# A change to a kernel

A Trainium2 kernel in raw Bass. Each change is traced through the code before it is run; then its result is given, and at the end why.

## The inputs

From the reference program:

~~~python
D_MODEL = 1024
BATCH = 1
SEQ = 1024
DEPTH = 1
DEC_BATCH = 8
DEC_SEQ = 1
PAST_LEN = 8192
PAGE_SIZE = 128
MIX_WIDTH = D_MODEL
SB_WIDTH = MIX_WIDTH // 2
SSM_WIDTH = MIX_WIDTH - SB_WIDTH
SB_HEAD_DIM = 64
SB_HEADS = SB_WIDTH // SB_HEAD_DIM
SB_BIAS_INIT = -8.0
SSM_GROUP = 16
SSM_GROUPS = SSM_WIDTH // SSM_GROUP
SSM_STATE = 64
D_FF = 2816
N_MEM = 256
X_HEADS = 4
X_HEAD_DIM = D_MODEL // X_HEADS
Q_BLOCK = 128
EPS = 1e-6
DT_MIN = 0.001
DT_MAX = 0.1
A_RE_CLIP = -1e-4
kernel_name = 'hymba_stickbreak_s5_macaron_step'
F32 = jnp.float32
~~~

The reference program's inputs, by name, type and shape:

~~~text
x_prompt: float32 [1, 1024, 1024]
x_sample: float32 [8, 1, 1024]
cache_k: float32 [1, 640, 128, 8, 64]
cache_v: float32 [1, 640, 128, 8, 64]
state_ssm_re: float32 [1, 8, 32, 64]
state_ssm_im: float32 [1, 8, 32, 64]
cache_mem_k: float32 [1, 8, 256, 4, 256]
cache_mem_v: float32 [1, 8, 256, 4, 256]
page_table: int32 [8, 64]
mem_prompt: float32 [1, 256, 1024]
g_ffn1: float32 [1, 1024]
w_ffn1_gate: float32 [1, 1024, 2816]
w_ffn1_up: float32 [1, 1024, 2816]
w_ffn1_down: float32 [1, 2816, 1024]
g_mix: float32 [1, 1024]
w_in: float32 [1, 1024, 2048]
sb_bias: float32 [1, 8]
ssm_a_re: float32 [1, 32, 64]
ssm_a_im: float32 [1, 32, 64]
ssm_log_dt: float32 [1, 32]
ssm_b_re: float32 [1, 32, 64, 16]
ssm_b_im: float32 [1, 32, 64, 16]
ssm_c_re: float32 [1, 32, 16, 64]
ssm_c_im: float32 [1, 32, 16, 64]
ssm_d: float32 [1, 512]
w_glu: float32 [1, 512, 512]
b_glu: float32 [1, 512]
g_sb_out: float32 [1, 512]
g_ssm_out: float32 [1, 512]
w_out: float32 [1, 1024, 1024]
g_xattn: float32 [1, 1024]
g_mem: float32 [1, 1024]
w_xq: float32 [1, 1024, 1024]
w_xk: float32 [1, 1024, 1024]
w_xv: float32 [1, 1024, 1024]
w_xo: float32 [1, 1024, 1024]
g_ffn2: float32 [1, 1024]
w_ffn2_gate: float32 [1, 1024, 2816]
w_ffn2_up: float32 [1, 1024, 2816]
w_ffn2_down: float32 [1, 2816, 1024]
g_final: float32 [1024]
~~~

## The kernel

This version passes the check below. Parts that the changes do not touch are left out, as marked.

~~~python
import math
from contextlib import ExitStack
import concourse.bass as bass
from concourse import mybir
from concourse.alu_op_type import AluOpType as ALU
F32 = mybir.dt.float32
F32R = mybir.dt.float32r
I32 = mybir.dt.int32
ACT = mybir.ActivationFunctionType
AX = mybir.AxisListType
ds = bass.ds
P = 128
# ... lines 13 to 16 left out
NT = NP + NS
# ... lines 18 to 26 left out
class Stream:
    def __init__(self, k, name, width=D, more=()):
# ... lines 29 to 31 left out
        self.begun = name in k.landed_ahead
        self.name, self.split_ahead, self.first = name, k.SPLIT_AHEAD.get(name, 0), k.FIRST_SLOT.get(name, 0)
        self.landed = list(k.landed_ahead[name]) if self.begun else []
# ... lines 35 to 39 left out
    def credits_dve(self, dve):
        dve.sem_inc(self.lo_done, self.ring)
    def load(self, eng, n, c, src, shape=None):
        if self.begun and isinstance(n, int) and n < RAW_RING:
# ... lines 44 to 54 left out
    def hi(self, act, n, c, turn, free=None, used=None):
# ... lines 56 to 61 left out
        if free is not None:
            act.wait_ge(free, used)
        act.activation(self.k.whi[(c + self.first) % W_RING][:, 0:self.width], self.slots[s][:, 0:self.width], ACT.Copy).then_inc(self.hi_done, 1)
    def lo(self, dve, n, c):
        dve.wait_ge(self.hi_done, n + 1)
        if isinstance(n, int) and n < self.split_ahead:
            dve.wait_ge(self.k.lo_ahead[self.name], n + 1)
            dve.sem_inc(self.lo_done, 1)
            return
        s = (c + self.first) % W_RING
        dve.tensor_tensor(self.k.wlo[s][:, 0:self.width], self.slots[self.slot(n, c)][:, 0:self.width],
                          self.k.whi[s][:, 0:self.width].bitcast(F32), ALU.subtract).then_inc(self.lo_done, 1)
# ... lines 74 to 90 left out
class Late:
    def __init__(self, k, name, tiles, src, gain, hi, lo, square=None, acc=None, root=None, mean=None, banks=(), blocks=KD,
                 first=1):
        self.k, self.tiles, self.src, self.gain, self.blocks, self.first_sums = k, tiles, src, gain, blocks, first
        self.has_root = root is not None
        self.hi_, self.lo_, self.square_, self.acc, self.root, self.mean_, self.banks = hi, lo, square, acc, root, mean, banks
# ... lines 97 to 106 left out
    def lo(self, v, m):
        t, k, t0, n = self.at(m)
        v.wait_ge(self.hi_done, m + 1)
        v.scalar_tensor_tensor(out=self.lo_[:, k, t0:t0 + n], in0=self.src(k, t0, n), scalar=self.gain(k),
                               in1=self.hi_[:, k, t0:t0 + n].bitcast(F32), op0=ALU.mult, op1=ALU.subtract).then_inc(self.lo_done, 1)
# ... lines 112 to 274 left out
class Project:
    def __init__(self, k, name, count, src, hi, lo, tiles, banks, blocks=KD, late=None, more=(), operand=None, prepared=False):
        self.prepared = prepared
        self.k, self.count, self.src, self.hi_, self.lo_, self.late, self.operand = k, count, src, hi, lo, late, operand
# ... lines 279 to 293 left out
    def credits_dve(self, v):
        self.w.credits_dve(v)
# ... lines 296 to 307 left out
            if not isinstance(n, int) or n + 3 < self.count:
                hi(n + 3, (c + 3) % 6, turn + ((c + 3) // 2 - c // 2))
            if beside:
                beside(n)
        if ahead:
            self.act_ahead(act)
        self.units(act, step)
    def weight_at(self, m):
        at = (0, 6, 12) if self.late.count() > 15 else (0, 3, 6)
        return at.index(m) if m in at else None
    def act_ahead(self, act):
        if not self.late or self.prepared:
            for n in range(3):
                self.w.hi(act, n, n, n // 2 + 1)
            return
        for m in range(self.late.count()):
            if (n := self.weight_at(m)) is not None:
                self.w.hi(act, n, n, n // 2 + 1)
            self.late.hi(act, m)
        if self.late.has_root:
            for t in range(len(self.tiles)):
                self.late.squares(act, t)
            for t in range(len(self.tiles)):
                self.late.roots(act, t)
    def dve_ahead(self, v):
        if not self.late or self.prepared:
            for n in range(3):
                self.w.lo(v, n, n)
            return
        self.w.lo(v, 0, 0)
        later = {self.late.count() - 4: 1, self.late.count() - 1: 2}
        for m in range(self.late.count()):
            self.late.lo(v, m)
            if m in later:
                self.w.lo(v, later[m], later[m])
        if self.late.has_root:
            for t in range(len(self.tiles)):
                self.late.adds(v, t)
    def dve(self, v, drain=None, ahead=True, beside=None):
        T = len(self.tiles)
        def step(n, c, turn):
            if drain:
                for t, (t0, size) in enumerate(self.tiles):
                    if self.late and self.late.has_root and not self.prepared and n == 0:
                        self.late.invert(v, t)
                    v.wait_ge(self.summed, n * T + (t + 1 + W_RING * T))
                    drain(n, c, t, t0, size, self.bank(c, t))
            if not isinstance(n, int) or n + 3 < self.count:
                self.w.lo(v, n + 3, (c + 3) % 6)
            if beside:
                beside(n)
        if ahead:
            self.dve_ahead(v)
        self.units(v, step)
    def pe(self, pe, beside=None):
        T = len(self.tiles)
        pe.sem_inc(self.summed, W_RING * T)
        def step(n, c, turn):
            self.w.ready(pe, n)
            for t, (t0, size) in enumerate(self.tiles):
                pe.wait_ge(self.drained, n * T + (t + 1))
                if self.operand and n == 0:
                    self.operand(pe, t)
                for k in range(self.blocks):
                    if self.late and not self.prepared and n == 0:
                        self.late.operand(pe, t, k)
                    i = three_passes(pe, self.k.ps[self.bank(c, t)][:, 0:size],
                                     self.k.whi[(c + self.w.first) % 3][:, k * P:(k + 1) * P],
                                     self.k.wlo[(c + self.w.first) % 3][:, k * P:(k + 1) * P],
                                     self.hi_[:, k, t0:t0 + size], self.lo_[:, k, t0:t0 + size], k == 0,
                                     k == self.blocks - 1)
                i.then_inc(self.summed, 1)
                if self.late and self.late.has_root and not self.prepared and n == self.late.first_sums:
                    self.late.sums(pe, t)
            if beside:
                beside(n)
        self.units(pe, step)
class Timetable:
    PER_GROUP = 12
    TICKS = 132
# ... lines 388 to 394 stand in the diff
    OWN = COLUMNS = VALUES + V_TICKS
    STORE = OWN + 1
    ROOM = (26, 22, 19, 29, 26, 29, 19, 29, 12, 19, 19, 19)
    def chunks(self, t):
        b, at = divmod(t, self.PERIOD)
        if b >= self.SCORED_HERE:
            return range(0)
        room = [self.ROOM[(b * self.PERIOD + x) % self.PER_GROUP] for x in range(self.PERIOD)]
        return range(b * self.CHUNKS + self.CHUNKS * sum(room[:at]) // sum(room),
                     b * self.CHUNKS + self.CHUNKS * sum(room[:at + 1]) // sum(room))
    def sample(self, t, after):
        b, rest = divmod(t - after + 1, self.PERIOD)
        return b - 1 if rest == 0 and 1 <= b <= self.SCORED_HERE else None
    def quads(self, t):
        b, at = divmod(t - self.VALUES - (self.PERIOD - 1), self.PERIOD)
        if not (0 <= b < self.WEIGHED_HERE and at < self.V_TICKS):
            return range(0)
        return range(b * self.QUADS + at * self.QUADS // self.V_TICKS,
                     b * self.QUADS + (at + 1) * self.QUADS // self.V_TICKS)
    def weighed(self, t, after):
        b = self.sample(t, after)
        return None if b is None or b >= self.WEIGHED_HERE else b
    def quads_before(self, t):
        return sum(len(self.quads(x)) for x in range(t))
class Decode:
    PAGES = 64
    KC = 2
    KR = 4
    VR = 8
    def __init__(self, k, name):
        self.k, a = k, k.a
        self.keys = a["cache_k"].rearrange("g p n -> p g n")
        self.values = a["cache_v"].rearrange("g p n -> p g n")
        self.kt = k.at(f"{name}_kt", [P, self.KR, self.KC * 512])
        self.vt = k.at(f"{name}_vt", [P, self.VR, 512])
        self.q = k.at(f"{name}_q", [P, 512])
        self.z = k.at(f"{name}_z", [P, 512])
        self.zb = k.at(f"{name}_zb", [P, 512])
        self.e = k.at(f"{name}_e", [P, 512])
        self.w = k.at(f"{name}_w", [P, 512])
        self.mask = k.at(f"{name}_mask", [P, 512])
        self.own = k.at(f"{name}_own", [P, 512])
        self.later_sb = self.own
        self.tri = k.at(f"{name}_tri", [P, P])
        self.bias = k.at(f"{name}_bias", [P, NS])
        self.pages = k.at(f"{name}_pages", [1, NS * self.PAGES], I32)
        self.tables_in = k.sem(f"{name}_tables_in")
        self.consts = k.sem(f"{name}_consts")
        self.q_in = k.sem(f"{name}_q_in")
        self.k_in = [k.sem(f"{name}_k_in{r}") for r in range(self.KR)]
        self.v_in = [k.sem(f"{name}_v_in{r}") for r in range(self.VR)]
        self.k_times_q = k.sem(f"{name}_k_times_q")
        self.scored = k.sem(f"{name}_scored")
        self.biased = k.sem(f"{name}_biased")
        self.kept = k.sem(f"{name}_kept")
        self.softplus_done = k.sem(f"{name}_softplus")
        self.sums = k.sem(f"{name}_sums")
        self.later = k.sem(f"{name}_later")
        self.within = k.sem(f"{name}_within")
        self.logw = k.sem(f"{name}_logw")
        self.weighted = k.sem(f"{name}_w_done")
        self.v_used = k.sem(f"{name}_v_used")
        self.own_done = k.sem(f"{name}_own_done")
        self.columns_done = k.sem(f"{name}_columns")
        self.stored = k.sem(f"{name}_stored")
    def load_tables(self, sp):
        sp.dma_start(self.pages[:, :], self.k.a["page_table"].rearrange("b g -> (b g)").rearrange("(a n) -> a n", a=1)).then_inc(self.tables_in, 16)
        sp.dma_start(self.bias[:, :], self.k.a["sb_bias"].rearrange("(a n) -> a n", a=1).to_broadcast([P, NS])).then_inc(self.tables_in, 16)
        sp.wait_ge(self.tables_in, 32)
    def load_k(self, sp, n):
        b, c = divmod(n, 32)
        if n >= self.KR:
            sp.wait_ge(self.scored, n - self.KR + 1)
        if c == 0:
            if b:
                sp.wait_ge(self.k_times_q, n)
            sp.dma_start(self.q[:, :], self.k.qs_dram[b:b + 1, :].to_broadcast([P, 512])).then_inc(self.q_in, 16)
        for j in range(self.KC):
            at = b * self.PAGES + c * self.KC + j
            page = sp.value_load(self.pages[0:1, at:at + 1], min_val=0, max_val=639)
# ... lines 475 to 567 left out
    def store(self, act, b):
        act.wait_ge(self.columns_done, b + 1)
        act.activation(self.k.osT[:, :, b:b + 1], self.k.ps[6][:, 0:4].rearrange("p (k a) -> p k a", a=1),
                       ACT.Copy).then_inc(self.stored, 1)
# ... lines 572 to 702 left out
class Values:
# ... lines 704 to 759 left out
    def store(self, act, b):
        act.wait_ge(self.columns_done, b + 1)
        act.activation(self.k.osT[:, :, self.FIRST + b:self.FIRST + b + 1],
                       self.k.ps[self.BANKS[b]][:, 0:4].rearrange("p (k a) -> p k a", a=1), ACT.Copy).then_inc(self.stored, 1)
class Kernel:
# ... lines 765 to 780 left out
    def persistent(self):
# ... lines 782 to 829 left out
        self.rows_out = self.sem("rows_out")
# ... lines 831 to 839 left out
    def samples_ahead(self):
# ... lines 841 to 918 left out
        with nc.Block() as block:
            @block.sync
            def _(sp):
# ... lines 922 to 935 left out
                for b, dst in enumerate((self.qs_dram, o["k_sample"], o["v_sample"], self.us_dram)):
                    sp.wait_ge(q["rows_sb"], b + 1)
                    sp.dma_start(dst, proj[:, b * 512:(b + 1) * 512]).then_inc(self.rows_out, 16)
# ... lines 939 to 1074 left out
            def _(v):
# ... lines 1076 to 1082 left out
                def tsc(out, x, s1, s2, op0, op1=None):
                    step(v.tensor_scalar(out, x, s1, s2, op0, op1) if op1 is not None else v.tensor_scalar(out, x, s1, None, op0))
# ... lines 1085 to 1175 left out
                def turn_more(n):
# ... lines 1177 to 1181 left out
                    if 2 * n < P:
# ... lines 1183 to 1185 left out
                        turn_by[:] = [nxt, turn_by[2], nxt] if cur is turn_by_start else [nxt, turn_by[2], turn_by[1]]
# ... lines 1187 to 1376 left out
                for c in range(8):
                    n = IN0 + c
                    if c == 4:
                        pe.wait_ge(q["p_scaled"], 2 * KD)
                    pe.wait_ge(landed[n % RING], 16 * (n // RING + 1))
                    for k in range(KD):
                        r = 32 * (k % 4)
                        i = mm(ps[BANKS_IN[c // 2]][r:r + 32, c % 2 * CH:(c % 2 + 1) * CH], hT[:, 1, k], wide_view(n)[:, k], start=k < 4, stop=k >= 4)
                    i.then_inc(q["used"], 1)
                    if c % 2 and c > 1:
                        out_rows(c // 2 - 1)
                out_rows(3)
    def ffn1(self):
        nc, a, ps = self.nc, self.a, self.ps
        self.cursor = self.arena
        name, tiles, gate, up, down = "ffn", PROMPT_TILES, a["w_ffn1_gate"], a["w_ffn1_up"], a["w_ffn1_down"]
        T, N, GROUPS, DOWNS, DR = 2, NP, FF // 256, 2 * KD, 2
        plan = Timetable()
        hhi, hlo = self.hhi, self.hlo
        self.cursor += 2 * 4 * KD * N
        ghi = self.at(f"{name}_ghi", [P, 2, N], F32R)
        glo = self.at(f"{name}_glo", [P, 2, N], F32R)
        sg = self.at(f"{name}_silu", [P, T, 512])
        gt = self.at(f"{name}_g", [P, T, 512])
        GATE, UP = (0, 1), (2, 3)
        DOWN = (4, 5, 2, 3, 0, 1, 4, 5, 2, 3, 0, 1, 2, 3, 4, 5)
        last_down = lambda bank: max(m for m in range(DOWNS) if DOWN[m] == bank)
        d = Decode(self, name)
        w = Stream(self, name)
        gate_ps = self.sem(f"{name}_gate_ps")
        up_ps = self.sem(f"{name}_up_ps")
        silu = self.sem(f"{name}_silu")
        g_done = self.sem(f"{name}_g_done")
        g_hi = self.sem(f"{name}_g_hi")
        g_lo = self.sem(f"{name}_g_lo")
        down_ps = self.sem(f"{name}_down_ps")
        drained = self.sem(f"{name}_drained")
        units = [("gate", 0, 0)]
        for i in range(GROUPS):
            units += [("up", i, 0), ("gate", i, 1), ("up", i, 1)]
            if i < GROUPS - 1:
                units += [("gate", i + 1, 0)]
            units += [("down", i, 0), ("down", i, 1)]
        number = {u: n for n, u in enumerate(units)}
        def weight_unit(n):
            kind, i, f = units[n]
            if kind == "down":
                return down.rearrange("(b p) n -> p b n", p=P)[:, i * 2 + f:i * 2 + f + 1, :], 1
            return (gate if kind == "gate" else up).rearrange("(k p) n -> p k n", p=P)[:, :, (i * 2 + f) * P:(i * 2 + f + 1) * P], 8
        def split_in(t):
            i, at = divmod(t, plan.PER_GROUP)
            n = {0: 2, 1: 3, 2: 4, 4: 5, 6: 6, 8: 7}.get(at)
            return [] if n is None or i * 6 + n >= len(units) else [i * 6 + n]
        def freed(n):
            kind, i, f = units[n - 3]
            if kind == "down":
                return down_ps, i * DOWNS + DOWNS + 1
            return (gate_ps if kind == "gate" else up_ps), i * (2 * T) + (f + 1) * T
        ticks = range(plan.TICKS)
        with nc.Block() as block:
            @block.sync
            def _(sp):
                def load(n):
                    if n < len(units):
                        src, parts = weight_unit(n)
                        w.load(sp, n, n % 6, src, parts)
                load(0)
                load(1)
                sp.wait_ge(self.rows_out, 64)
                d.load_tables(sp)
                load(2)
                load(3)
                for n in range(d.KR):
                    d.load_k(sp, n)
                for t in ticks:
                    for n in split_in(t):
                        load(n + RAW_RING)
                    for n in plan.chunks(t):
                        if n + d.KR < plan.SCORED_HERE * plan.CHUNKS:
                            d.load_k(sp, n + d.KR)
                w.next_stage(sp, len(units), "in")
            @block.gpsimd
# ... lines 1459 to 1465 stand in the diff
                        begun = n + 1
            @block.scalar
            def _(act):
                act.sem_inc(silu, T)
                w.hi(act, 0, 0, 1)
                w.hi(act, 1, 1, 1)
                def hi(n):
                    w.hi(act, n, n % 6, n // 2 + 1, *(freed(n) if n >= 3 else (None, None)))
                def silu_tile(i, f, t):
                    act.wait_ge(gate_ps, i * (2 * T) + (f * T + t + 1))
                    act.wait_ge(g_done, i * (2 * T) + (f * T + t + 1))
                    act.activation(sg[:, t], ps[GATE[t]], ACT.Silu).then_inc(silu, 1)
                def g_hi_tile(i, f, t):
                    act.wait_ge(g_done, i * (2 * T) + (f * T + t + 1 + T))
                    act.wait_ge(down_ps, i * DOWNS + 1)
                    act.activation(ghi[:, f, t * 512:(t + 1) * 512], gt[:, t], ACT.Copy).then_inc(g_hi, 1)
                def beside(t):
                    if (b := plan.sample(t, plan.KEEP)) is not None:
# ... lines 1484 to 1495 stand in the diff
                        g_hi_tile(i, 1, at - 6)
                    for n in split_in(t):
                        hi(n)
                    if at in (3, 4):
                        silu_tile(i, 1, at - 3)
                    elif at in (7, 8) and i + 1 < GROUPS:
                        silu_tile(i + 1, 0, at - 7)
                    beside(t)
                for t in range(plan.TICKS, plan.TICKS + plan.PERIOD):
                    beside(t)
                act.wait_ge(self.weights_kept, 16 * (plan.SCORED_HERE - plan.WEIGHED_HERE))
            @block.vector
            def _(v):
                w.credits_dve(v)
# ... lines 1510 to 1517 stand in the diff
                    v.wait_ge(g_lo, i * (2 * T) + (f * T + t + 1))
                    v.tensor_tensor(gt[:, t], sg[:, t], ps[UP[t]], ALU.mult).then_inc(g_done, 1)
                def g_lo_tile(i, f, t):
                    v.wait_ge(g_hi, i * (2 * T) + (f * T + t + 1))
                    part = slice(t * 512, (t + 1) * 512)
                    v.tensor_tensor(glo[:, f, part], gt[:, t], ghi[:, f, part].bitcast(F32), ALU.subtract).then_inc(g_lo, 1)
                def beside(t):
                    if (b := plan.sample(t, plan.SOFT)) is not None:
                        d.softplus(v, b)
                    if (b := plan.sample(t, plan.LATER)) is not None:
                        d.later_pages(v, b)
                    if (b := plan.sample(t, plan.LOGW)) is not None:
                        d.log_weights(v, b)
                    if (b := plan.weighed(t, plan.OWN)) is not None:
                        d.own_heads(v, b)
                def drain(i, m):
                    tile, k = divmod(m, KD)
                    x = self.xT[:, k, tile * 512:(tile + 1) * 512]
                    v.wait_ge(down_ps, i * DOWNS + (m + 2))
                    v.scalar_tensor_tensor(out=x, in0=ps[DOWN[m]], scalar=0.5, in1=x, op0=ALU.mult,
                                           op1=ALU.add).then_inc(drained, 1)
                for t in ticks:
                    i, at = divmod(t, plan.PER_GROUP)
                    chunks = iter(plan.chunks(t))
                    tiles_down = iter(range(4 * (at - 8), 4 * (at - 7)) if at >= 8 else ())
                    def drain_next():
                        m = next(tiles_down, None)
                        if m is not None:
                            drain(i, m)
                    def score_next():
                        n = next(chunks, None)
                        if n is not None:
                            d.score(v, n)
                            drain_next()
                            d.score_heads(v, n)
                            drain_next()
                    if at in (1, 2):
# ... lines 1555 to 1562 stand in the diff
                        g_lo_tile(i, 0, at - 2)
                    elif at in (6, 7):
                        g_lo_tile(i, 1, at - 6)
                    score_next()
                    score_next()
                    for m in tiles_down:
                        drain(i, m)
                    if (b := plan.sample(t, 0)) is not None:
                        d.add_bias(v, b)
                for t in range(plan.TICKS, plan.TICKS + plan.PERIOD):
                    beside(t)
            @block.tensor
            def _(pe):
                pe.sem_inc(down_ps, 1)
                def unit_tile(kind, i, f, t):
                    is_up = kind == "up"
                    n = number[kind, i, f]
                    if t == 0:
                        w.ready(pe, n)
                    pe.wait_ge(g_done if is_up else silu, i * (2 * T) + (f * T + t + 1))
                    bank = (UP if is_up else GATE)[t]
                    if is_up and f == 0 and i:
                        pe.wait_ge(drained, (i - 1) * DOWNS + last_down(bank) + 1)
                    elif not is_up and f == 1 and i:
                        pe.wait_ge(drained, (i - 1) * DOWNS + last_down(bank) + 1)
                    for k in range(KD):
                        last = three_passes(pe, ps[bank], self.whi[n % 3][:, k * P:(k + 1) * P],
                                            self.wlo[n % 3][:, k * P:(k + 1) * P], hhi[:, k, t * 512:(t + 1) * 512],
                                            hlo[:, k, t * 512:(t + 1) * 512], k == 0, k == KD - 1)
                    last.then_inc(up_ps if is_up else gate_ps, 1)
                def down_tile(i, m):
                    t, k = divmod(m, KD)
                    n0 = number["down", i, 0]
                    if m == 0:
                        w.ready(pe, n0)
                        w.ready(pe, n0 + 1)
                    if k == 0:
                        pe.wait_ge(g_lo, i * (2 * T) + (2 * T + t + 1))
                    before = [x for x in range(m) if DOWN[x] == DOWN[m]]
                    if before:
                        pe.wait_ge(drained, i * DOWNS + before[-1] + 1)
                    elif DOWN[m] in GATE:
                        units_of_gate = min(2 * i + 3, 2 * GROUPS)
                        pe.wait_ge(silu, units_of_gate * T + DOWN[m] - GATE[0] + 1)
                    elif DOWN[m] in UP:
                        pe.wait_ge(g_done, i * (2 * T) + (T + DOWN[m] - UP[0] + 1 + T))
                    elif i:
                        pe.wait_ge(drained, (i - 1) * DOWNS + last_down(DOWN[m]) + 1)
                    for f in range(2):
                        j = three_passes(pe, ps[DOWN[m]], self.whi[(n0 + f) % 3][:, k * P:(k + 1) * P],
                                         self.wlo[(n0 + f) % 3][:, k * P:(k + 1) * P], ghi[:, f, t * 512:(t + 1) * 512],
                                         glo[:, f, t * 512:(t + 1) * 512], f == 0, f == 1)
                    j.then_inc(down_ps, 1)
                def beside(t):
                    for n in plan.quads(t):
                        d.weigh(pe, n)
                    if (b := plan.weighed(t, plan.COLUMNS)) is not None:
                        d.columns(pe, b)
                    if (b := plan.sample(t, plan.SUMS)) is not None:
                        d.page_sums(pe, b)
                    if (b := plan.sample(t, plan.TRI)) is not None:
                        d.within_page(pe, b)
                unit_tile("gate", 0, 0, 0)
                unit_tile("gate", 0, 0, 1)
                for t in ticks:
                    i, at = divmod(t, plan.PER_GROUP)
                    if at < 6:
                        unit_tile(("up", "gate", "up")[at // 2], i, (0, 1, 1)[at // 2], at % 2)
                    elif at < 8:
                        if i + 1 < GROUPS:
                            unit_tile("gate", i + 1, 0, at - 6)
                    else:
                        for m in range(4 * (at - 8), 4 * (at - 7)):
                            down_tile(i, m)
                    beside(t)
                for t in range(plan.TICKS, plan.TICKS + plan.PERIOD):
                    beside(t)
    def seven_operands(self, name):
        H, KH = NT // 2, KD // 2
        block = KH * H * 4 / 1024
        where = {"b11": (4, 5), "t2": (6, 7), "t3": (0, 1), "t4": (2, 12), "b21": (3, 8), "t1": (9, 13), "b22": (10, 11)}
        hi = [self.place(f"{name}_{x}_hi", [P, KH, H], block * h, F32R) for x, (h, _) in where.items()]
        lo = [self.place(f"{name}_{x}_lo", [P, KH, H], block * l, F32R) for x, (_, l) in where.items()]
        sums = {x: self.place(f"{name}_{x}", [P, KH, H], block * (16 if x == "t3" else l)) for x, (_, l) in where.items()}
        return hi, lo, [sums[x] for x in where], self.place(f"{name}_acc", [P, 3, 344], 14 * block)
    def seven_ahead(self, proj, gain):
        tiles = ALL_TILES
        H, KH = NT // 2, KD // 2
        B11, T2, T3, T4, _, T1, _ = range(7)
        hi, lo, total, acc = self.seven = self.seven_operands("ffn2")
# ... lines 1653 to 1674 left out
        def dve(v):
            def beside(n):
                k = n % KH
                if n >= KH:
# ... lines 1679 to 1688 left out
                    v.tensor_tensor(lo[T2][:, k], total[T2][:, k], hi[T2][:, k].bitcast(F32), ALU.subtract).then_inc(t2_lo, 1)
# ... lines 1690 to 1696 left out
                if n < KH:
                    v.wait_ge(b11_hi, k + 1)
                    v.scalar_tensor_tensor(out=lo[B11][:, k], in0=x[:, k, 0:H], scalar=g(k), in1=hi[B11][:, k].bitcast(F32), op0=ALU.mult,
# ... lines 1700 to 1705 left out
    def ffn_by_seven(self, name, gate, up, down, gain):
# ... lines 1707 to 1711 left out
        H, S, KH = NT // 2, NT // 4, KD // 2
# ... lines 1713 to 1761 left out
        with self.nc.Block() as block:
# ... lines 1763 to 1874 left out
            def _(v):
# ... lines 1876 to 1904 left out
                def combine(i, n, out, in0, in1, op=ALU.add, done=None):
                    if done is not None:
# ... lines 1907 to 2029 left out
            def _(pe):
                def product(i, ph, j, free=None, count=0):
# ... lines 2032 to 2034 left out
                    if free is not None:
# ... lines 2036 to 2096 left out
    def project_in(self):
# ... lines 2098 to 2112 left out
        with nc.Block() as block:
# ... lines 2114 to 2128 left out
            def _(v):
                proj.credits_dve(v)
# ... lines 2131 to 2391 left out
    def ssm(self):
# ... lines 2393 to 2446 left out
        with nc.Block() as block:
# ... lines 2448 to 2475 left out
            def _(act):
# ... lines 2477 to 2517 left out
                for b in range(Values.COUNT):
                    late_v.store(act, b)
# ... lines 2520 to 2543 left out
            def _(v):
                glu.credits_dve(v)
# ... lines 2546 to 2562 left out
                H = T // 2
# ... lines 2564 to 2607 left out
                for n in range(2):
                    glu.w.lo(v, n, n)
                for t_, (t0, n) in enumerate(ALL_TILES):
# ... lines 2611 to 2613 left out
                    if t_ == 0:
                        glu.w.lo(v, 2, 2)
                v.wait_ge(q["ystores"], 64)
                v.wait_ge(q["taken"], kinds["turn"] + 9)
                def beside_gate(n):
                    if n == 0:
                        for m in range(KD):
                            m_late.lo(v, m)
# ... lines 2622 to 2633 left out
            def _(pe):
# ... lines 2635 to 2651 left out
                def weigh(count):
                    for _ in range(count):
                        n = next(quads_of_values, None)
                        if n is not None:
# ... lines 2656 to 2724 left out
    def memory(self):
# ... lines 2726 to 2745 left out
        with nc.Block() as block:
# ... lines 2747 to 2773 left out
            def _(v):
                proj.credits_dve(v)
# ... lines 2776 to 2809 left out
    def add_product(self, name, weight, hi, lo, next_stage, late=None, after=None, ahead=None):
        nc, a = self.nc, self.a
        proj = Project(self, name, KD, lambda n, c, half: a[weight].rearrange("(k p) n -> p k n", p=P)[:, :, ds(n * P, P)],
                       hi, lo, ALL_TILES, [0, 1, 2, 3, 4, 5], late=late)
        act_ahead, dve_ahead = ahead(proj) if ahead else (None, None)
        with nc.Block() as block:
# ... lines 2816 to 2825 left out
            def _(v):
                proj.credits_dve(v)
# ... lines 2828 to 2835 left out
    def mix(self):
        place = self.place
        hi = place("mix_hi", [P, KD, NT], 0, F32R)
        lo = place("mix_lo", [P, KD, NT], 81, F32R)
        late = Late(self, "mix_n", ALL_TILES, lambda k, t0, n: (self.oT, self.ossm)[k // 4][:, k % 4, t0:t0 + n],
                    lambda k: self.gains[:, 6, k:k + 1], hi, lo)
        self.add_product("mix", "w_out", hi, lo, "xq", late, lambda sp: sp.wait_ge(self.memory_stored, 32))
    def cross_queries(self):
# ... lines 2844 to 2855 left out
        with nc.Block() as block:
# ... lines 2857 to 2863 left out
            def _(v):
                proj.credits_dve(v)
# ... lines 2866 to 3138 left out
~~~

## The check

Each version is built for the chip and then run in the instruction-level simulator with its race detector on. The run must end, and the outputs must be finite and agree with the reference within bounds. A version can fail by a data race, a semaphore race, a deadlock, NaN or inf, wrong values, a read of memory that it has not written, or a refusal by the build. The simulator fills memory that was never written with NaN and refuses most reads of bytes that still belong to an earlier tile.

## Change 1, to the kernel above

~~~diff
--- before.py
+++ after.py
@@ -388,7 +388,7 @@
     PERIOD = 17
     CHUNKS = 32
     QUADS = 16
-    V_TICKS = 15
+    V_TICKS = 16
     SCORED_HERE = 7
     WEIGHED_HERE = 6
     KEEP, SOFT, SUMS, LATER, TRI, LOGW, WEIGH, VALUES = range(1, 9)
@@ -1459,7 +1459,11 @@
             def _(pool):
                 d.prepare(pool)
                 begun = 0
+                pool.wait_ge(self.rows_out, 64)
+                w.lo(pool, 1, 1)
                 for t in ticks:
+                    for n in split_in(t):
+                        w.lo(pool, n, n % 6)
                     until = min(4 * plan.quads_before(t) + d.VR, plan.WEIGHED_HERE * d.PAGES)
                     for n in range(begun, until if t >= plan.PERIOD + 2 else 0):
                         d.load_v(pool, n)
@@ -1484,12 +1488,12 @@
                         d.log_keep(act, b)
                     if (b := plan.sample(t, plan.WEIGH)) is not None:
                         d.weights(act, b)
-                    if (b := plan.weighed(t, plan.STORE)) is not None:
-                        d.store(act, b)
                 silu_tile(0, 0, 0)
                 silu_tile(0, 0, 1)
                 for t in ticks:
                     i, at = divmod(t, plan.PER_GROUP)
+                    if (b := plan.weighed(t, plan.STORE)) is not None:
+                        d.store(act, b)
                     if at in (2, 3):
                         g_hi_tile(i, 0, at - 2)
                     elif at in (6, 7):
@@ -1510,8 +1514,6 @@
                 v.sem_inc(g_done, T)
                 v.sem_inc(g_lo, T)
                 w.lo(v, 0, 0)
-                v.wait_ge(self.rows_out, 64)
-                w.lo(v, 1, 1)
                 def g_tile(i, f, t):
                     v.wait_ge(up_ps, i * (2 * T) + (f * T + t + 1))
                     v.wait_ge(silu, i * (2 * T) + (f * T + t + 1 + T))
@@ -1555,8 +1557,6 @@
                         g_tile(i, 0, at - 1)
                     elif at in (5, 6):
                         g_tile(i, 1, at - 5)
-                    for n in split_in(t):
-                        w.lo(v, n, n % 6)
                     beside(t)
                     score_next()
                     if at in (2, 3):
~~~

### Trace

1. The hunks:
 - `V_TICKS` 15→16: moves `quads`, `OWN`, `COLUMNS` and `STORE`.
 - gpsimd: new `wait_ge(self.rows_out, 64)`, `w.lo(pool, 1, 1)`, and a `w.lo(pool, n, n % 6)` loop. They touch raw slots, `whi`, `wlo`, `hi_done`, `lo_done`.
 - scalar: `d.store` moves from the end of `beside(t)` to the head of the tick (bank 6, `columns_done`, `stored`).
 - vector: `wait_ge(rows_out, 64)` and `w.lo(v, 1, 1)` go; `w.lo(v, 0, 0)` stays.
 - vector: the `split_in` loop goes.

2. Timetable. `VALUES` is 8, so `COLUMNS = OWN = 24`, `STORE = 25`. Quads of sample b run at ticks 24+17b to 39+17b, one per tick (16·1//16). `columns` and `own_heads` fall at 40+17b, `store` at 41+17b, and quads of b+1 start at 41+17b. For b=5: quads 109..124, columns 125, store 126. All are below 132, so a store loop over `ticks` alone loses none.

3. `own` doubles as `later_sb`. For b+1, `later_pages` is at 37+17b and `log_weights` at 39+17b; `own_heads(b)` is at 40+17b, after both. The next `later_pages` is at 54+17b. In program order the shared buffer keeps its turns. `weights(b+1)` is at 40+17b, after the last quad of b at 39+17b; its waits are in left-out lines.

4. Can the earlier `store` deadlock? At tick 41 ScalarE waits for PE's columns of tick 40. PE at group position 9 needs silu from position 8; gate tiles at 6, 7 need silu from 3, 4; down at 8 needs `g_lo` from `g_hi` at 6. None needs ScalarE work from the next tick, so no cycle appears there.

5. Can Pool's `load_v` hold back a split? At tick t the split precedes that tick's loads; loads of t-1 ask only for quads before t-1. PE through t-2 uses units split at those ticks or earlier: unit 2 split at 0, used at 2; unit 3 at 1, used at 4; unit 7 at 8, used at 12. No loop is found on printed lines.

6. Operand legality: `tensor_tensor` subtract reads the raw slot and `whi.bitcast(F32)` and writes `wlo`, all in SBUF. GPSIMD can do that elementwise work; no PSUM is involved.

7. The removed `rows_out` wait on VectorE: does something there now run early? `g_tile(0,0,0)` waits `up_ps`, whose unit 1 needs Pool's split, issued after `rows_out`. Key scoring follows `load_k`, which SP issues after its own `rows_out` wait. The first of these closures goes through `lo_done`.

8. Who increments `lo_done`? VectorE: `dve.sem_inc(self.lo_done, self.ring)`, then an increment by 1 in `w.lo(v, 0, 0)`. Pool: `.then_inc(self.lo_done, 1)` for n = 1, 2, 3 and on. Before the change one in-order queue made every increment, so a count named a particular unit. Now two engines raise it.

9. Is Pool's n=1 ordered after VectorE's n=0? `lo` for n=1 waits `self.hi_done, n + 1`, which is 2, raised by ScalarE's `w.hi(act, 0, 0, 1)` and `w.hi(act, 1, 1, 1)`. Pool also waits `rows_out` 64, raised by DMAs. Neither visible wait names VectorE's split of unit 0. The `split_ahead` branch would not help: it still raises `lo_done` from each engine separately. The Trainium overview page states that engines have independent streams and synchronize only through semaphores.

10. Consequence, with ring R: after credits `lo_done` is R. Unit 0 split gives R+1; unit 1 split gives R+1 too if it lands first. A wait for the first split can then be met by Pool's increment before VectorE's increment for unit 0. `w.ready(pe, 0)` is the consumer of that split, and reuse of raw slot 0 depends on it as well; both bodies are left out, but `lo_done` with its ring credit is the completion signal the class provides.

11. Later units: n=2 onward come from Pool alone, so order holds once both first increments have landed. The exposed point is the start, n=0 against n=1.

12. Weighing: the moved store and the 16-tick timetable close. The shared `lo_done` at units 0 and 1 does not, and it is met first, at the block's start. It is forecast as a semaphore race; resulting stale data would be secondary. The remaining doubt is an ordering wait in unseen lines of `hi`.

Verdict before the run: it fails with a semaphore race (chance of passing: 14 in 100).

### Result

The version failed with a semaphore race.

~~~text
SemaphoreRace: Pool (I-8469) increments semaphore 166:ffn_lo_done from 3 to 4 and is not ordered after PE (I-16602)'s wait for it >= 3, which can be met by DVE (I-14904) (incremented it to 2), DVE (I-14909) (incremented it to 3) and also by DVE (I-14904) (incremented it to 2) and this update: on hardware the wait may pass after either.
~~~

## Trying a fix

Steps 8 to 11 found this fault. In the message DVE raises `ffn_lo_done` to 2 (the credits) and 3 (split 0), while Pool's update to 4 could replace split 0 in PE's wait for 3. Pool must wait for `w.ring + 1` before its first `w.lo`.

~~~diff
--- before.py
+++ after.py
@@ -1461,4 +1461,5 @@
                 begun = 0
                 pool.wait_ge(self.rows_out, 64)
+                pool.wait_ge(w.lo_done, w.ring + 1)
                 w.lo(pool, 1, 1)
                 for t in ticks:
~~~

The new wait for 3 can be met only by VectorE's credits and its increment for unit 0, so every Pool increment follows both. VectorE's split needs no printed Pool work, and no cycle appears. Increments from unit 1 on stay in one queue. The remaining risk lies in left-out lines: the waits of the decode buffers under the 16-tick timetable and moved store, and work on VectorE that its old `rows_out` wait may have ordered. Chance of passing: 77 in 100.

The patched version passed the check.

The run confirms that this one wait closes the reported race, with the Pool splits, the moved store and the 16 ticks kept; it was not run on a chip. It cures the fault, and gives up only Pool's chance to split unit 1 before unit 0 is done. "Pool must wait" is too strong: all the splits from VectorE's queue, which also gives the credits, would be ordered too. That 2 is the credits and 3 the increment for unit 0 follows from the message and the printed order of VectorE's only two increments; the pass agrees with it. No run tested the other hunks alone.

## Why change 1 failed

A count names a particular unit only while each increment that it does not count comes in a known order: after the increments that it counts, or after the wait itself. Before the change VectorE's in-order queue made the credits, unit 0 and unit 1 follow each other, and that queue was the only protection. The rule comes from the message (the wait "may pass after either") and from the overview page of the Trainium skill: engines synchronize only through semaphores. On a chip PE could read `wlo[0]` before it is written, if VectorE's `w.lo(v, 0, 0)` writes it here; the value of `SPLIT_AHEAD`, which may leave it only an increment, is left out. The window is likely narrow, since Pool first runs `d.prepare(pool)` and waits for `rows_out` (not run).

The trace in hindsight. Steps 8 to 10 decided it, and what they say of the order of the increments holds. Step 10's R is 2 by the message, so R+1 is the reported wait for 3. Recounted, the timetable of steps 2 and 3 holds (quads of sample 5 at 109 to 124, store at 126), as do the positions in steps 4 and 5. Steps 3 and 10 leaned on left-out bodies (`weights`, `w.ready`). The result settles step 12's doubt about an unseen ordering wait: there is none. The patched version keeps the moved store and the 16 ticks, so neither fails this check.

To carry over. When work that increments a counting semaphore moves to another engine, list every remaining incrementer, initial credits and first trips included, and look for what orders each new increment either after the increments that a wait counts or after that wait itself.
